# A change to a kernel

A Trainium2 kernel in raw Bass. Each change is traced through the code before it is run; then its result is given, and at the end why.

## The inputs

From the reference program:

~~~python
D_MODEL = 1024
BATCH = 1
SEQ = 256
DEPTH = 1
D_MIX = D_MODEL
D_ATT = D_MIX // 2
ATT_HEAD_DIM = 64
ATT_HEADS = D_ATT // ATT_HEAD_DIM
D_MLSTM = D_MIX - D_ATT
MLSTM_HEADS = 4
MLSTM_HEAD_DIM = D_MLSTM // MLSTM_HEADS
IN_WIDTH = 3 * D_ATT + 4 * D_MLSTM + 2 * MLSTM_HEADS
MOBA_BLOCK = 256
MOBA_TOPK = 3
MOBA_Q_CHUNK = 32
ROPE_THETA = 10000.0
MLSTM_CHUNK = 128
CONV_WIDTH = 4
N_GROUPS = 4
EXPERTS_PER_GROUP = 8
N_EXPERTS = N_GROUPS * EXPERTS_PER_GROUP
TOP_K_EXPERTS = 2
D_EXPERT = 512
MOE_BLOCK_ROWS = 256
NORM_EPS = 1e-6
NEG_INF = -1e30
DEPTH_2 = 2
N_MEM = 256
EPS = 1e-6
SEQ_WIDTH = 2 * D_MODEL
XA_HEADS = 4
XA_HEAD_DIM = D_MODEL // XA_HEADS
XA_WIDTH = XA_HEADS * XA_HEAD_DIM
MIX_WIDTH = SEQ_WIDTH + XA_WIDTH
GLA_HEADS = 4
GLA_DK = (D_MODEL // 2) // GLA_HEADS
GLA_DV = SEQ_WIDTH // GLA_HEADS
GLA_RANK = 16
GLA_TAU = 16.0
GLA_CHUNK = 64
S5_GROUP = 16
S5_GROUPS = SEQ_WIDTH // S5_GROUP
S5_STATE = 64
S5_CHUNK = 128
S5_DT_MIN = 1e-3
S5_DT_MAX = 1e-1
def setup_inputs(seed=0):
    out = dict(first_inputs(seed))
    for name, value in second_inputs(seed + 1).items():
        if name != "x":
            out[name + "_2"] = value
    return out
def setup_inputs(seed=0):
    import zlib
    import numpy as np
    out = dict(_drawn_inputs(seed))
    spreads = {}
    factors = {'norm1_g': 5.428,
     'conv_b': 8.0,
     'attn_out_g': 7.101,
     'mlstm_out_g': 8.0,
     'norm2_g': 3.912,
     'b_rg': 8.0,
     'b_re': 7.808,
     'norm_w_2': 3.109,
     'mem_norm_w_2': 8.0,
     'gla_gate_bias_2': 2.916,
     'gla_out_norm_w_2': 6.811,
     's5_lam_re_2': 200.0,
     's5_b_glu_2': 64.0,
     'final_norm_w_2': 22.489,
     's5_lam_im_2': 25.304,
     's5_log_step_2': 27.68,
     's5_b_re_2': 35.664,
     's5_b_im_2': 35.544,
     's5_c_re_2': 35.08,
     's5_c_im_2': 35.136}
    for name, (base, spread) in spreads.items():
        noise = np.random.default_rng([zlib.crc32(name.encode()), seed]).standard_normal(out[name].shape)
        drawn = base * np.exp(spread * noise) if base else spread * noise
        out[name] = jnp.asarray(drawn.astype(out[name].dtype))
    for name, factor in factors.items():
        out[name] = (out[name] * factor).astype(out[name].dtype)
    return out
~~~

## The kernel

This version passes the check below. Parts that the changes do not touch are left out, as marked.

~~~python
from contextlib import ExitStack
import numpy as np
import concourse.bass as bass
from concourse import mybir
F32 = mybir.dt.float32
I32 = mybir.dt.int32
U32 = mybir.dt.uint32
ALU = mybir.AluOpType
ACT = mybir.ActivationFunctionType
AX = mybir.AxisListType.X
P = 128
TOK = 256
TT = TOK // P
D = 1024
# ... lines 15 to 20 stand in the diff
TWO_PI = 2.0 * np.pi
TWO_PI_A = 6.28125
TWO_PI_B = float(np.float32(int((TWO_PI - TWO_PI_A) * 2 ** 21) / 2 ** 21))
TWO_PI_C = float(np.float32(TWO_PI - TWO_PI_A - TWO_PI_B))
ROUND = 12582912.0
N_ADA, N_IN, N_OUT, N_EXP = 12, 7, 2, 32
# ... lines 27 to 34 stand in the diff
T_S5_OUT = T_GLU + 8
# ... lines 36 to 44 stand in the diff
COLS = {}
_at = 0
for _name, _n in (("c", 8), ("b_ada", 32), ("norm1_g", 8), ("norm2_g", 8), ("conv_w", 32), ("conv_b", 8),
# ... lines 48 to 50 left out
N_COLS = _at
ROWS = {}
_at = 0
for _name, _n in (("b_g1", 1024), ("b_g2", 1024), ("attn_out_g", 512), ("mlstm_out_g", 512), ("norm_f_g", 1024),
                  ("b_router", 36), ("gla_bias", 512), ("gla_out_g", 512), ("final_norm", 1024)):
# ... lines 56 to 58 left out
class Core:
    def __init__(self, nc, ctx, dram):
        self.nc, self.ctx, self.dram = nc, ctx, dram
        self.ring = self.sb("ring", [P, RING, TILE])
        self.const = self.sb("const", [P, N_CONST])
        self.cols = self.sb("cols", [P, N_COLS])
        self.rows = self.sb("rows", [P, N_ROWS])
        self.x = self.sb("x", [P, TT, D])
        self.hT = self.sb("hT", [P, KD, TOK])
# ... lines 68 to 72 left out
        self.ps = ctx.enter_context(nc.psum_tensor("ps", [P, 8, 512], F32))
        self.stage_sems = None
        self.landed = [self.sem(f"weights_landed_{j}") for j in range(RING)]
        self.tile_done = self.sem("tile_done")
        self.stage_sems = []
    def sb(self, name, shape, dt=F32, ctx=None):
        return (ctx or self.ctx).enter_context(self.nc.sbuf_tensor(name, shape, dt))
    def sem(self, name):
        if self.stage_sems is None:
            return self.ctx.enter_context(self.nc.semaphore(name))
        self.stage_sems.append(self.nc.alloc_semaphore(name))
        return self.stage_sems[-1]
# ... lines 85 to 88 left out
    def c(self, name):
        a, b = CONSTS[name]
        return self.const[:, a:b]
# ... lines 92 to 99 left out
    def wait_tile(self, pe, n):
        pe.wait_ge(self.landed[n % RING], 16 * (n // RING + 1))
def bc(ap, axis, n):
    ap = ap.unsqueeze(axis)
    shape = list(ap.shape)
# ... lines 105 to 112 stand in the diff
    body = (n1 - n0) // RING
    if body > 1:
        with sp.Fori(0, body) as i:
            for j in range(RING):
                sp.wait_ge(k.tile_done, i * RING + (n0 + j - (RING - 1)))
                sp.dma_start(k.ring[:, (n0 + j) % RING, :],
                             k.dram["weights"][bass.ds(i * RING + (n0 + j), 1)].rearrange("a p n -> (a p) n")
                             ).then_inc(k.landed[(n0 + j) % RING], 16)
# ... lines 121 to 123 left out
def tm_tile(k, pe, n, lhs, out, k0=0):
# ... lines 125 to 127 left out
        for kk in range(KD):
            last = pe.matmul(out[:, t, :], lhs[:, k0 + kk, t * P:(t + 1) * P], w[:, kk, :],
                             start=(kk == 0), stop=(kk == KD - 1))
    last.then_inc(k.tile_done, 1)
def fm_tile(k, pe, n, rhs, out, k0=0):
# ... lines 133 to 135 left out
        for kk in range(KD):
            last = pe.matmul(out[:, f, :], w[:, kk, f * P:(f + 1) * P], rhs[:, k0 + kk, :],
                             start=(kk == 0), stop=(kk == KD - 1))
    last.then_inc(k.tile_done, 1)
# ... lines 140 to 144 left out
class NormT:
    def __init__(self, k, name, x, ctx, xn):
# ... lines 147 to 149 left out
        self.summed = k.sem(f"{name}_squares_summed")
        self.rstd_ready = k.sem(f"{name}_rstd_ready")
        self.scaled = k.sem(f"{name}_scaled")
        self.turned = k.sem(f"{name}_turned")
        self.done = k.sem(f"{name}_done")
    def act(self, act):
        for t in range(TT):
            act.activation(self.xn[:, t, :], self.x[:, t, :], ACT.Square,
                           accum_out=self.ss[:, t:t + 1]).then_inc(self.summed, 1)
    def pool(self, pool):
        pool.wait_ge(self.summed, TT)
        rsqrt_mean(self.k, pool, self.rstd[:], self.ss[:], D).then_inc(self.rstd_ready, 1)
# ... lines 162 to 169 left out
    def dve_out(self, dve, out, scale, shift=None):
        dve.wait_ge(self.turned, KD)
        src = self.k.ps[:, 0:4, :].rearrange("p b (f t) -> p (b f) t", f=2)
        for f in range(KD):
            dve.tensor_scalar(out[:, f, :], src[:, f, :], scale[:, f:f + 1],
                              None if shift is None else shift[:, f:f + 1], ALU.mult,
                              *(() if shift is None else (ALU.add,))).then_inc(self.done, 1)
# ... lines 177 to 180 left out
    return pool.tensor_tensor(out=out, in0=out, in1=k.c("minus_half")[:, 0:n], op=ALU.pow)
# ... lines 182 to 205 left out
def stage_modulation(k):
    nc, d = k.nc, k.dram
    with ExitStack() as ctx:
# ... lines 209 to 222 left out
        small_in, rows_in, x_in, mem_in, pos_in = (k.sem(s) for s in ("small_in", "rows_in", "x_in", "mem_in", "pos_in"))
        cexp_ready, csil_ready, row_out, angles_ready, tables_ready, cols_done = (
            k.sem(s) for s in ("cexp_ready", "csil_ready", "gate_rows_out", "angles_ready", "tables_ready", "cols_done"))
        mod_ps, row_ps = k.ps[:, 6, :], k.ps[:, 4:6, :]
        with nc.Block() as block:
            @block.sync
            def _(sp):
                sp.dma_start(k.cols[:], d["cols"]).then_inc(small_in, 16)
                sp.dma_start(k.const[:], d["consts"]).then_inc(small_in, 16)
                for n in range(RING):
                    sp.dma_start(k.ring[:, n, :], d["weights"][n]).then_inc(k.landed[n], 16)
                sp.dma_start(pos[:], d["positions"]).then_inc(pos_in, 16)
                sp.dma_start(mem[:], d["mem"]).then_inc(mem_in, 16)
                sp.dma_start(k.x[:], d["x"]).then_inc(x_in, 16)
                sp.dma_start(k.rows[:], d["rows"].partition_broadcast(P)).then_inc(rows_in, 16)
                stream(k, sp, T_ADA, T_ADA + N_ADA)
            @block.scalar
            def _(act):
                act.wait_ge(small_in, 32)
                act.activation(cexp[:], k.col("c", 0, KD), ACT.Exp, scale=-1.0).then_inc(cexp_ready, 1)
                act.wait_ge(mem_in, 16)
                norm_m.act(act)
                act.wait_ge(x_in, 16)
                norm_x.act(act)
                act.wait_ge(angles_ready, 2)
                act.activation(k.sin[:], red[:], ACT.Sin).then_inc(tables_ready, 1)
                act.activation(k.cos[:], redc[:], ACT.Sin).then_inc(tables_ready, 1)
            @block.gpsimd
            def _(pool):
                norm_m.pool(pool)
                norm_x.pool(pool)
            @block.vector
            def _(dve):
# ... lines 256 to 263 left out
                dve.sem_inc(row_out, 1)
# ... lines 265 to 268 left out
                    dve.tensor_scalar(ang[:, t, :], k.c("inv_freq"), posf[:, t:t + 1], None, ALU.mult)
# ... lines 270 to 276 left out
                for half, gate in enumerate(("b_g1", "b_g2")):
                    for j in range(2):
                        dve.wait_ge(k.tile_done, 6 * half + 5 + j)
# ... lines 280 to 321 left out
        def _(sp):
            sp.dma_start(a["w_gate"][:], k.dram["w_gate"]).then_inc(wg_in, 16)
            stream(k, sp, T_IN, T_IN + N_IN)
# ... lines 325 to 465 left out
def stage_conv(k, a):
    nc = k.nc
    with ExitStack() as ctx:
        acc = k.sb("conv_acc", [P, KD, TOK], ctx=ctx)
# ... lines 470 to 481 left out
            def _(pool):
                pool.memset(q4[:], 0.0).then_inc(arow, 1)
# ... lines 484 to 556 left out
            def _(pe):
                pe.wait_ge(m_ready, 1)
                pe.wait_ge(e_ready, 1)
                for t in range(TT):
                    last = pe.transpose(k.ps[:, t, 0:P], q4[:, t * P:(t + 1) * P], k.c("ident"))
                last.then_inc(quads_ready, 1)
def stage_mlstm(k, a):
    nc = k.nc
    with ExitStack() as ctx:
# ... lines 566 to 571 left out
        a_bc, masked, d_exp, s_raw, s_ready, kt, kw_ready, c_done, c_out, num0, num1, inter = (
            k.sem(s) for s in ("a_bc", "d_masked", "d_exp", "s_raw", "s_ready", "k_turned", "kw_ready", "c_done", "c_out",
# ... lines 574 to 579 left out
        acc = lambda i, h: k.ps[:, i + h // 2, 256 * (h % 2):256 * (h % 2) + 129]
# ... lines 581 to 609 left out
            def _(act):
                act.wait_ge(masked, 1)
                for h in range(4):
                    for t in range(TT):
                        s = slice(t * P, (t + 1) * P)
                        last = act.activation(dm[:, h, s], dm[:, h, s], ACT.Exp, bias=b_col(h, t))
                last.then_inc(d_exp, 1)
# ... lines 617 to 621 left out
                    last = dve.tensor_tensor(dm[:, :, s], abc[:, :, s], bc(k.c("causal_t"), 1, 4), ALU.add)
# ... lines 623 to 655 left out
def stage_out_projection(k, a):
    nc = k.nc
    with ExitStack() as ctx:
# ... lines 659 to 666 left out
        squares, rstd_ready, sig_exp, mix_ready, mix_turned, mixT_ready, x_ready, logits, router_in = (
            k.sem(s) for s in ("mix_squares", "head_rstd_ready", "sig_exp", "mix_ready", "mix_turned", "mixT_ready",
                               "x_ready", "logits_done", "router_in"))
        tps = k.ps[:, 0:4, :].rearrange("p b (f t) -> p (b f) t", f=2)
        groups = ((0, 512, 64, 0, 8, "attn_out_g"), (512, 1024, 128, 8, 12, "mlstm_out_g"))
        with nc.Block() as block:
# ... lines 673 to 679 stand in the diff
                act.wait_ge(x_ready, 1)
                norm.act(act)
            @block.gpsimd
# ... lines 683 to 688 left out
                    last = pool.tensor_tensor(out=rstd[:, t, :], in0=rstd[:, t, :], in1=k.c("minus_half")[:, 0:12],
                                              op=ALU.pow)
# ... lines 691 to 693 left out
            def _(dve):
# ... lines 695 to 717 left out
                for n in range(N_OUT):
                    dve.wait_ge(k.tile_done, T_OUT + n + 1)
# ... lines 720 to 728 left out
            def _(pe):
# ... lines 730 to 735 left out
                pe.wait_ge(norm.done, KD)
                pe.wait_ge(router_in, 16)
                for t in range(TT):
                    for kk in range(KD):
                        last = pe.matmul(k.ps[:, 4 + t, 0:36], k.hT[:, kk, t * P:(t + 1) * P], w_router[:, kk, :],
# ... lines 741 to 764 stand in the diff
                dve.drain()
                dve.tensor_copy(g8[:, :, 0:4], a["logits"][:, :, 0:4])
                dve.drain()
# ... lines 768 to 770 left out
                for t in range(TT):
                    dve.max_index(gi[:, t, :], gm[:, t, :], g8[:, t, :])
                    dve.tensor_scalar(ge[:, t, :], a["logits"][:, t, 0:4], gm[:, t, 0:1], None, ALU.subtract)
                dve.drain()
# ... lines 775 to 781 stand in the diff
                                      a["logits"][:, t, 4:36].rearrange("p (g e) -> p g e", g=4),
                                      bc(gmask[:, t, :], 2, 8), ALU.mult)
                dve.drain()
                dve.tensor_scalar(gmask[:], gmask[:], -NEG, NEG, ALU.mult, ALU.add)
# ... lines 786 to 790 left out
                for t in range(TT):
                    dve.max(et[:, t, :], em[:, t, :])
                dve.drain()
                for t in range(TT):
                    dve.max_index(ei[:, t, :], et[:, t, :], em[:, t, :])
# ... lines 796 to 801 stand in the diff
                dve.drain()
                dve.tensor_tensor(w1[:], w1[:], gs[:], ALU.mult)
                dve.drain()
                dve.reciprocal(w1[:], w1[:])
                dve.drain()
# ... lines 807 to 878 stand in the diff
        xn = k.sb("xn2", [P, TT, D], ctx=ctx)
        f = NormT(k, "norm_f", k.x, ctx, xn)
        g = NormT(k, "gla_norm", k.x, ctx, xn)
        x_ready, x_normed = k.sem("moe_added"), k.sem("x_normed")
        with nc.Block() as block:
            @block.vector
            def _(dve):
                dve.tensor_tensor(a["moe"][:], a["moe"][:], bc(k.row("b_g2"), 1, TT), ALU.mult)
                dve.drain()
                dve.tensor_tensor(k.x[:], k.x[:], a["moe"][:], ALU.add).then_inc(x_ready, 1)
# ... lines 889 to 897 left out
            def _(act):
                act.wait_ge(x_ready, 1)
                f.act(act)
                act.wait_ge(x_normed, 1)
                g.act(act)
            @block.gpsimd
            def _(pool):
                f.pool(pool)
                g.pool(pool)
            @block.tensor
            def _(pe):
                g.pe(pe)
def first_block(k):
    stage_modulation(k)
    with ExitStack() as ctx:
        a = {
# ... lines 914 to 918 left out
            "gate_rows": k.sb("gate_rows", [4, 2, TOK], ctx=ctx),
            "a_rows": k.sb("a_rows", [4, TOK], ctx=ctx),
            "gcol": k.sb("gcol", [P, TT, P], ctx=ctx),
# ... lines 922 to 933 stand in the diff
        stage_first_end(k, a)
def stage_tiles(k, name, first, specs, sp_extra=None, pe_extra=None, dve_extra=None):
    outs = {e: k.sem(f"{name}_out_{e}") for e in ("dve", "act")}
    nth = [sum(s[3] == spec[3] for s in specs[:m + 1]) for m, spec in enumerate(specs)]
    with k.nc.Block() as block:
        @block.sync
        def _(sp):
            if sp_extra:
                sp_extra(sp)
            stream(k, sp, first, first + len(specs))
        @block.tensor
        def _(pe):
            for m, (kind, src, k0, _engine, _write) in enumerate(specs):
                if m >= 3:
                    pe.wait_ge(outs[specs[m - 3][3]], nth[m - 3])
                if kind == "tm":
                    tm_tile(k, pe, first + m, src, pair(k, m), k0)
                else:
                    fm_tile(k, pe, first + m, src, pair_fm(k, m), k0)
            if pe_extra:
                pe_extra(pe)
        def write_out(engine, which):
            for m, (kind, _src, _k0, owner, write) in enumerate(specs):
                if owner == which:
                    engine.wait_ge(k.tile_done, first + m + 1)
                    write(engine, pair(k, m) if kind == "tm" else pair_fm(k, m)).then_inc(outs[which], 1)
        @block.vector
        def _(dve):
            write_out(dve, "dve")
            if dve_extra:
                dve_extra(dve)
        @block.scalar
        def _(act):
            write_out(act, "act")
# ... lines 968 to 976 left out
def stage_gla_gate(k, a):
    with ExitStack() as ctx:
# ... lines 979 to 983 left out
        r_done, rT_ready, g_pre, abs_ready, log_ready, g_ready, cum_done, exp_done, dec_ready, turned = (
            k.sem(s) for s in ("r_done", "rT_ready", "g_pre", "g_abs_ready", "g_log_ready", "g_ready", "cum_done",
                               "decay_exp_done", "decayed", "gla_turned"))
        q, key = a["qk"][:, :, 0:512], a["qk"][:, :, 512:1024]
        with k.nc.Block() as block:
# ... lines 989 to 1011 left out
            def _(act):
# ... lines 1013 to 1020 left out
                act.activation(a["decay"][:], k.ps[:, 6, 0:16], ACT.Exp).then_inc(exp_done, 1)
            @block.vector
            def _(dve):
# ... lines 1024 to 1035 left out
                dve.wait_ge(exp_done, 1)
# ... lines 1037 to 1043 left out
def stage_gla(k, a):
    HT = TOK // 2
    with ExitStack() as ctx:
# ... lines 1047 to 1049 left out
        att_done, att_ready, upd_done, state_ready, tile_out, o_ready, o_copied, summed, rstd_ready, o_normed, turned, gated = (
            k.sem(s) for s in ("att_done", "att_ready", "state_update_done", "state_ready", "o_tile_out", "o_ready",
# ... lines 1052 to 1055 left out
        with k.nc.Block() as block:
            @block.tensor
            def _(pe):
# ... lines 1059 to 1078 left out
                for t in range(TT):
# ... lines 1080 to 1090 left out
                    last.then_inc(o_ready, 1) if t else pe.sem_inc(o_ready, 1)
# ... lines 1092 to 1131 left out
            def _(act):
                act.wait_ge(tile_out, 1)
                act.wait_ge(o_copied, 1)
                for t in range(TT):
                    for h in range(4):
                        i = 4 * t + h
                        act.activation(junk[:], v[:, t, h * 512:(h + 1) * 512], ACT.Square,
                                       accum_out=ss[:, i:i + 1]).then_inc(summed, 1)
                        act.drain()
            @block.gpsimd
            def _(pool):
                pool.wait_ge(summed, 8)
                rsqrt_mean(k, pool, rstd[:], ss[:], 512).then_inc(rstd_ready, 1)
def stage_memory_attention(k, a, name):
    with ExitStack() as ctx:
# ... lines 1147 to 1150 left out
        scored, max_ready, exp_done, p_ready, turned, pT_ready, out_done = (
# ... lines 1152 to 1178 left out
            def _(act):
                act.wait_ge(max_ready, 1)
                for i in range(8):
                    last = act.activation(p[:, i, :], s_ps[:, i, :], ACT.Exp, bias=mx[:, i:i + 1], scale=1.0 / 16.0,
                                          accum_out=rs[:, i:i + 1])
                last.then_inc(exp_done, 1)
# ... lines 1185 to 1203 left out
def gla_layer(k):
    with ExitStack() as ctx:
        sb = lambda n, s: k.sb(n, s, ctx=ctx)
        a = {"zT": sb("gla_zT", [P, 24, TOK])}
        with ExitStack() as mid:
            sm = lambda n, s: k.sb(n, s, ctx=mid)
            a |= {"xqT": sm("gla_xqT", [P, 8, TOK]), "kmT": sm("gla_kmT", [P, 8, TOK]), "vm": sm("gla_vm", [P, TT, 1024])}
            with ExitStack() as inner:
# ... lines 1212 to 1215 left out
                def load(sp):
                    sp.dma_start(a["w_rank"][:], k.dram["w_rank"]).then_inc(low_in, 16)
                    sp.dma_start(a["w_up"][:], k.dram["w_up"]).then_inc(low_in, 16)
                    sp.wait_ge(low_in, 32)
# ... lines 1220 to 1241 left out
        def _(act):
            norm.act(act)
        @block.gpsimd
        def _(pool):
            norm.pool(pool)
        @block.vector
        def _(dve):
            norm.dve_scale(dve)
            norm.dve_out(dve, k.hT, gain)
        @block.tensor
        def _(pe):
            norm.pe(pe)
# ... lines 1254 to 1256 left out
        sb = lambda name, w: k.sb(name, [P, w], ctx=ctx)
# ... lines 1258 to 1265 left out
            def _(sp):
                for dst, name in ((lr, "lam_re_f"), (li, "lam_im_f"), (ls, "log_step_f"), (lrs, "lam_re_s"),
                                  (lis, "lam_im_s"), (lss, "log_step_s")):
                    sp.dma_start(dst[:], k.dram[name]).then_inc(lam_in, 16)
            @block.scalar
            def _(act):
                act.wait_ge(lam_in, 96)
                act.activation(dt[:], ls[:], ACT.Exp)
                act.activation(lss[:], lss[:], ACT.Exp).then_inc(dt_ready, 1)
                act.wait_ge(args_ready, 1)
                act.activation(mag[:], mag[:], ACT.Exp)
                act.activation(a["decay"][:], a["decay"][:], ACT.Exp)
                act.activation(s[:], th[:], ACT.Sin)
                act.activation(c[:], c[:], ACT.Sin).then_inc(trig_ready, 1)
# ... lines 1280 to 1316 left out
def stage_s5_scan(k, a):
    with ExitStack() as ctx:
        sb = lambda name, s: k.sb(name, s, ctx=ctx)
# ... lines 1320 to 1325 left out
        bb_ready, bu_done, u_staged, frac_ready, trig, x_ready, y_done, y_out = (
            k.sem(f"s5_{x}") for x in ("b_bar_ready", "bu_done", "u_staged", "frac_ready", "trig", "x_ready", "y_done", "y_out"))
        iota = bc(k.c("iota256"), 1, 4)
        with k.nc.Block() as block:
            @block.sync
            def _(sp):
                with sp.Fori(0, 8) as i:
                    for j in range(2):
                        f = i * 2 + j
                        sp.wait_ge(y_out, i * 2 + (1 + j))
                        sp.dma_start(braw[:, j], k.dram["s5_b"][bass.ds(f, 1)].rearrange("a p c s -> (a p) c s")).then_inc(bc_in[j], 16)
                        sp.dma_start(craw[:, j], k.dram["s5_c"][bass.ds(f, 1)].rearrange("a p q c h -> (a p) q c h")).then_inc(bc_in[j], 16)
# ... lines 1338 to 1358 left out
            def _(pe):
                with pe.Fori(0, 8) as i:
                    for j in range(2):
# ... lines 1362 to 1374 left out
                        last.then_inc(y_done, 1)
            @block.scalar
            def _(act):
                with act.Fori(0, 8) as i:
                    for j in range(2):
                        act.wait_ge(frac_ready, i * 2 + (1 + j))
                        act.activation(sin[:], frac[:], ACT.Sin, scale=6.2831845)
                        act.activation(cos[:], ang[:], ACT.Sin, scale=-6.2831845, bias=a["half_pi"][:]).then_inc(trig, 1)
            @block.vector
            def _(dve):
                dve.sem_inc(y_out, 2)
                with dve.Fori(0, 8) as i:
                    for j in range(2):
                        dve.tensor_tensor(ang[:], bc(a["turns"][:, bass.ds(i * 8 + 4 * j, 4)], 2, TOK), iota, ALU.mult)
                        dve.tensor_copy(a["u_stage"][:, j, :], a["uT"][:, bass.ds(i * 2 + j, 1), :].rearrange("p a t -> p (a t)")).then_inc(u_staged, 1)
# ... lines 1390 to 1421 left out
                        dve.wait_ge(y_done, i * 2 + (1 + j))
                        u = a["uT"][:, bass.ds(i * 2 + j, 1), :].rearrange("p a t -> p (a t)")
                        dve.scalar_tensor_tensor(out=u, in0=u, scalar=k.cols[:, bass.ds(i * 2 + (COLS["s5_d"][0] + j), 1)],
                                                 in1=k.ps[:, 4 + j, 0:TOK], op0=ALU.mult, op1=ALU.add).then_inc(y_out, 1)
def stage_glu_gate(k, a):
    sig_ready, gated = k.sem("sig_ready"), k.sem("y_gated")
    with k.nc.Block() as block:
        @block.scalar
        def _(act):
            for f in range(16):
                act.activation(a["glu"][:, f, :], a["glu"][:, f, :], ACT.Sigmoid, bias=k.col("s5_b_glu", f)).then_inc(sig_ready, 1)
        @block.vector
        def _(dve):
            z = a["zT"][:, 0:16, :]
            dve.tensor_tensor(z, z, a["uT"][:], ALU.mult)
            dve.wait_ge(sig_ready, 16)
            dve.drain()
            dve.tensor_tensor(z, z, a["glu"][:], ALU.mult)
# ... lines 1440 to 1442 left out
        def _(act):
            act.activation(a["uT"][:], a["uT"][:], ACT.Gelu_apprx_tanh)
# ... lines 1445 to 1457 left out
                def _(dve):
                    dve.memset(a["half_pi"][:], float(np.pi / 2))
# ... lines 1460 to 1487 left out
            def _(act):
                norm.act(act)
            @block.gpsimd
            def _(pool):
                norm.pool(pool)
            @block.vector
            def _(dve):
                dve.wait_ge(norm.rstd_ready, 1)
                for t in range(TT):
                    dve.scalar_tensor_tensor(out=k.x[:, t, :], in0=k.x[:, t, :], scalar=norm.rstd[:, t:t + 1],
                                             in1=k.row("final_norm"), op0=ALU.mult, op1=ALU.mult)
# ... lines 1499 to 1507 left out
def store(k, out):
    stored = k.sem("stored")
    with k.nc.Block() as block:
        @block.sync
        def _(sp):
            sp.dma_start(out.rearrange("a (t p) d -> p (a t) d", p=P), k.x[:]).then_inc(stored, 16)
            sp.wait_ge(stored, 16)
def constants():
    c = np.zeros((P, N_CONST), np.float32)
    p = np.arange(P)
    def put(name, value):
        a, b = CONSTS[name]
        c[:, a:b] = np.asarray(value, np.float32).reshape(P, -1)
    put("ident", np.eye(P))
    q = p[:, None, None] + P * np.arange(TT)[None, :, None]
# ... lines 1523 to 1529 stand in the diff
    put("one_hot4", hot)
    same = p[:, None] // 64 == p[None, :] // 64
    put("chunk_tri", same & (p[:, None] <= p[None, :]))
    put("chunk_suffix", same & (p[:, None] > p[None, :]))
# ... lines 1534 to 1539 stand in the diff
    def feature(v):
        v = v.reshape(16, 8, 1, -1)
        return np.broadcast_to(v, (16, 8, 16, v.shape[-1])).transpose(1, 2, 0, 3).reshape(P, -1)
# ... lines 1543 to 1558 left out
def kernel(**inputs):
# ... lines 1560 to 1562 left out
    def wide(w, rows=1024, width=512):
# ... lines 1564 to 1570 left out
    groups = [
        ada, wide(w_in[:, :3584]), wide(g["w_out"][0]),
        np.stack([g["w1"][0].reshape(N_EXP, KD, P, 512).transpose(0, 2, 1, 3).reshape(N_EXP, P, TILE),
                  g["w3"][0].reshape(N_EXP, KD, P, 512).transpose(0, 2, 1, 3).reshape(N_EXP, P, TILE),
                  g["w2"][0].reshape(N_EXP, 4, P, 1024).transpose(0, 2, 1, 3).reshape(N_EXP, P, TILE)],
                 axis=1).reshape(3 * N_EXP, P, TILE),
# ... lines 1577 to 1582 stand in the diff
        return v.reshape(n, P).T
    cols = np.zeros((P, N_COLS), np.float32)
    def put_col(name, value):
# ... lines 1586 to 1596 left out
    put_col("s5_d", by_feature(g["s5_d_2"][0], 16))
    put_col("s5_b_glu", by_feature(g["s5_b_glu_2"][0], 16))
    put_col("b_gate", g["b_gate"][0].reshape(2, 4).T)
# ... lines 1600 to 1606 stand in the diff
        "w_router": np.concatenate([g["w_rg"][0], g["w_re"][0]], axis=1).reshape(KD, P, 36).transpose(1, 0, 2),
        "w_rank": gla[:, 3072:3088].reshape(KD, P, 16).transpose(1, 0, 2), "w_up": g["gla_w_gate_up_2"][0],
        **s5_arrays(g),
    }
    nc = bacc.Bacc("TRN2", target_bir_lowering=False, num_devices=1)
    fed, dram = {}, {}
    for name, value in arrays.items():
        fed[f"in_{name}"] = np.ascontiguousarray(value)
        dram[name] = nc.dram_tensor(f"in_{name}", value.shape, mybir.dt.from_np(value.dtype), kind="ExternalInput").ap()
# ... lines 1616 to 1618 left out
~~~

## The check

Each version is built for the chip and then run in the instruction-level simulator with its race detector on. The run must end, and the outputs must be finite and agree with the reference within bounds. A version can fail by a data race, a semaphore race, a deadlock, NaN or inf, wrong values, a read of memory that it has not written, or a refusal by the build. The simulator fills memory that was never written with NaN and refuses most reads of bytes that still belong to an earlier tile.

## Change 1, to the kernel above

~~~diff
--- before.py
+++ after.py
@@ -15,6 +15,7 @@
 KD = D // P
 EPS = 1e-6
 NEG = -1e30
+SLOTS = 64
 RING = 3
 TILE = 4096
 PI = 3.1415925
@@ -27,8 +28,7 @@
 T_ADA = 0
 T_IN = T_ADA + N_ADA
 T_OUT = T_IN + N_IN
-T_MOE = T_OUT + N_OUT
-T_GLA = T_MOE + 3 * N_EXP
+T_GLA = T_OUT + N_OUT
 T_GLA_OUT = T_GLA + 18
 T_S5 = T_GLA_OUT + 6
 T_GLU = T_S5 + 16
@@ -36,9 +36,10 @@
 T_END = T_S5_OUT + 6
 CONSTS = {}
 _at = 0
-for _name, _n in (("ident", 128), ("causal", 512), ("causal_t", 128), ("inv_freq", 32), ("iota32", 32),
+for _name, _n in (("ident", 128), ("causal", 512), ("causal_t", 128), ("inv_freq", 32), ("iota64", 64),
                   ("one_hot4", 512), ("chunk_tri", 128), ("chunk_suffix", 128), ("chunk_ind", 2),
-                  ("iota256", 256), ("minus_half", 16)):
+                  ("iota256", 256), ("minus_half", 16),
+                  ("before", 128), ("ones", 128), ("slot_limits", 3)):
     CONSTS[_name] = (_at, _at + _n)
     _at += _n
 N_CONST = _at
@@ -105,8 +106,9 @@
     shape[axis] = n
     return ap.broadcast_to(shape)
 def stream(k, sp, used_from, used_to):
-    n0, n1 = max(used_from, 1) + RING - 1 if used_from else RING, min(used_to + RING, T_END)
-    n0 = used_from + RING
+    n0, n1 = used_from + RING, min(used_to + RING, T_END)
+    if used_to < T_GLA:
+        n1 = min(n1, T_GLA)
     def load(n, j):
         sp.wait_ge(k.tile_done, n - (RING - 1))
         sp.dma_start(k.ring[:, j, :], k.dram["weights"][n]).then_inc(k.landed[j], 16)
@@ -673,7 +675,9 @@
             @block.sync
             def _(sp):
                 sp.dma_start(w_router[:], k.dram["w_router"]).then_inc(router_in, 16)
-                stream(k, sp, T_OUT, T_OUT + N_OUT)
+                for j in range(RING):
+                    sp.wait_ge(k.tile_done, T_GLA - RING + j + 1)
+                    sp.dma_start(k.ring[:, j, :], k.dram["experts"][j]).then_inc(a["expert_landed"][j], 16)
             @block.scalar
             def _(act):
                 act.activation(sig[:], a["o_m"][:], ACT.Exp, scale=-1.0).then_inc(sig_exp, 1)
@@ -741,24 +745,31 @@
                                          start=(kk == 0), stop=(kk == KD - 1))
                 last.then_inc(logits, 1)
 def stage_route(k, a):
-    nc = k.nc
     with ExitStack() as ctx:
-        g8 = k.sb("g8", [P, TT, 8], ctx=ctx)
-        gm = k.sb("g_top", [P, TT, 8], ctx=ctx)
-        gi = k.sb("g_idx", [P, TT, 8], U32, ctx=ctx)
-        gf = k.sb("g_idx_f", [P, TT, 8], ctx=ctx)
-        ge = k.sb("g_exp", [P, TT, 4], ctx=ctx)
-        gs = k.sb("g_sum", [P, TT], ctx=ctx)
-        gmask = k.sb("g_mask", [P, TT, 4], ctx=ctx)
-        em = k.sb("e_masked", [P, TT, 32], ctx=ctx)
-        et = k.sb("e_top", [P, TT, 8], ctx=ctx)
-        ei = k.sb("e_idx", [P, TT, 8], U32, ctx=ctx)
-        ef = k.sb("e_idx_f", [P, TT, 8], ctx=ctx)
-        dl = k.sb("e_gap", [P, TT], ctx=ctx)
-        w1 = k.sb("w_first", [P, TT], ctx=ctx)
-        w2 = k.sb("w_second", [P, TT], ctx=ctx)
-        gap_ready, exp_done = k.sem("gap_ready"), k.sem("route_exp_done")
-        with nc.Block() as block:
+        sb = lambda name, s, dt=F32: k.sb(name, s, dt, ctx=ctx)
+        g8, gm, gi, gf = sb("g8", [P, TT, 8]), sb("g_top", [P, TT, 8]), sb("g_idx", [P, TT, 8], U32), sb("g_idx_f", [P, TT, 8])
+        ge, gs, gmask = sb("g_exp", [P, TT, 4]), sb("g_sum", [P, TT]), sb("g_mask", [P, TT, 4])
+        em, et = sb("e_masked", [P, TT, 32]), sb("e_top", [P, TT, 8])
+        ei, ef = sb("e_idx", [P, TT, 8], U32), sb("e_idx_f", [P, TT, 8])
+        dl, w1, w2 = sb("e_gap", [P, TT]), sb("w_first", [P, TT]), sb("w_second", [P, TT])
+        is1, is2, chosen = sb("is_first", [P, TT, 32]), sb("is_second", [P, TT, 32]), sb("chosen", [P, TT, 32])
+        over, most = sb("over", [P, 3]), sb("most", [P, 1])
+        gap_ready, exp_done, chosen_ready, ranked, h_turned = (
+            k.sem(s) for s in ("gap_ready", "route_exp_done", "chosen_ready", "ranked", "h_turned_back"))
+        with k.nc.Block() as block:
+            @block.tensor
+            def _(pe):
+                for t in range(TT):
+                    for f in range(KD):
+                        last = pe.transpose(k.ps[:, 2 * t + f // 4, (f % 4) * P:(f % 4 + 1) * P],
+                                            k.hT[:, f, t * P:(t + 1) * P], k.c("ident"))
+                last.then_inc(h_turned, 1)
+                pe.wait_ge(chosen_ready, 1)
+                pe.matmul(k.ps[:, 4, 0:32], k.c("before"), chosen[:, 0, :], start=True, stop=True)
+                pe.matmul(k.ps[:, 4, 32:64], k.c("before"), chosen[:, 1, :], start=True, stop=False)
+                pe.matmul(k.ps[:, 4, 32:64], k.c("ones"), chosen[:, 0, :], start=False, stop=True)
+                pe.matmul(k.ps[:, 5, 0:32], k.c("ones"), chosen[:, 0, :], start=True, stop=False)
+                pe.matmul(k.ps[:, 5, 0:32], k.c("ones"), chosen[:, 1, :], start=False, stop=True).then_inc(ranked, 1)
             @block.vector
             def _(dve):
                 dve.memset(g8[:], -3e38)
@@ -775,7 +786,7 @@
                 dve.tensor_copy(gf[:], gi[:])
                 dve.drain()
                 for t in range(TT):
-                    dve.tensor_scalar(gmask[:, t, :], k.c("iota32")[:, 0:4], gf[:, t, 0:1], None, ALU.is_equal)
+                    dve.tensor_scalar(gmask[:, t, :], k.c("iota64")[:, 0:4], gf[:, t, 0:1], None, ALU.is_equal)
                 dve.drain()
                 for t in range(TT):
                     dve.tensor_tensor(em[:, t, :].rearrange("p (g e) -> p g e", g=4),
@@ -796,6 +807,12 @@
                 dve.tensor_tensor(dl[:], et[:, :, 1], et[:, :, 0], ALU.subtract).then_inc(gap_ready, 1)
                 dve.drain()
                 dve.tensor_copy(ef[:], ei[:])
+                dve.drain()
+                for t in range(TT):
+                    dve.tensor_scalar(is1[:, t, :], k.c("iota64")[:, 0:32], ef[:, t, 0:1], None, ALU.is_equal)
+                    dve.tensor_scalar(is2[:, t, :], k.c("iota64")[:, 0:32], ef[:, t, 1:2], None, ALU.is_equal)
+                dve.drain()
+                dve.tensor_tensor(chosen[:], is1[:], is2[:], ALU.add).then_inc(chosen_ready, 1)
                 dve.wait_ge(exp_done, 1)
                 dve.tensor_reduce(gs[:], ge[:], AX, ALU.add)
                 dve.tensor_scalar(w1[:], dl[:], 1.0, None, ALU.add)
@@ -807,72 +824,178 @@
                 dve.tensor_tensor(w2[:], w1[:], dl[:], ALU.mult)
                 dve.drain()
                 for t in range(TT):
-                    dve.tensor_scalar(a["comb"][:, t, :], k.c("iota32"), ef[:, t, 0:1], w1[:, t:t + 1], ALU.is_equal, ALU.mult)
-                    dve.tensor_scalar(em[:, t, :], k.c("iota32"), ef[:, t, 1:2], w2[:, t:t + 1], ALU.is_equal, ALU.mult)
-                dve.drain()
-                dve.tensor_tensor(a["comb"][:], a["comb"][:], em[:], ALU.add)
-                dve.memset(a["moe"][:], 0.0)
+                    dve.tensor_scalar(is1[:, t, :], is1[:, t, :], w1[:, t:t + 1], None, ALU.mult)
+                    dve.tensor_scalar(is2[:, t, :], is2[:, t, :], w2[:, t:t + 1], None, ALU.mult)
+                dve.drain()
+                dve.tensor_tensor(a["comb"][:, :, 0:N_EXP], is1[:], is2[:], ALU.add)
+                dve.wait_ge(ranked, 1)
+                r = a["rank"][:, :, 0:N_EXP]
+                dve.scalar_tensor_tensor(out=r, in0=k.ps[:, 4, 0:64].rearrange("p (t e) -> p t e", t=TT), scalar=1.0,
+                                         in1=chosen[:], op0=ALU.add, op1=ALU.mult)
+                dve.tensor_reduce(most[:], k.ps[:, 5, 0:32], AX, ALU.max)
+                dve.drain()
+                dve.tensor_scalar(r, r, -1.0, None, ALU.add)
+                dve.tensor_tensor(over[:], most[:].broadcast_to([P, 3]), k.c("slot_limits"), ALU.is_gt)
+                dve.drain()
+                dve.tensor_scalar(a["rank"][:, :, N_EXP:N_EXP + 1], a["rank"][:, :, 0:1], -float(SLOTS), None, ALU.add)
+                dve.tensor_copy(a["comb"][:, :, N_EXP:N_EXP + 1], a["comb"][:, :, 0:1])
+                dve.tensor_reduce(most[:], over[:], AX, ALU.add)
+                dve.drain()
+                dve.tensor_scalar(a["passes"][:], most[:], 1.0, None, ALU.add)
             @block.scalar
             def _(act):
                 act.wait_ge(gap_ready, 1)
                 act.activation(ge[:], ge[:], ACT.Exp)
                 act.activation(dl[:], dl[:], ACT.Exp).then_inc(exp_done, 1)
+                act.wait_ge(h_turned, 1)
+                act.copy(a["h2"][:], k.ps[:, 0:4, :].rearrange("p (t b) c -> p t (b c)", t=TT))
 def stage_experts(k, a):
-    nc = k.nc
     with ExitStack() as ctx:
-        gate = k.sb("gate", [P, 4, TOK], ctx=ctx)
-        act_t = k.sb("act_t", [P, 4, TOK], ctx=ctx)
-        silu_done, a_ready, y_done, y_out = (k.sem(s) for s in ("silu_done", "act_ready", "y_done", "y_out"))
-        h1, h3 = (k.ps[:, 2 * i:2 * i + 2, :].rearrange("p b (f t) -> p (b f) t", f=2) for i in range(2))
-        y = k.ps[:, 4:8, :].rearrange("p (n t) c -> p n t c", n=2)
-        t0 = T_MOE // RING
-        with nc.Block() as block:
+        sb = lambda name, s: k.sb(name, s, ctx=ctx)
+        sel, selw = sb("sel", [P, TT, SLOTS]), sb("sel_weighted", [P, TT, SLOTS])
+        selT = sb("selT", [SLOTS, 2, TOK])
+        xg = sb("x_gathered", [P, KD, SLOTS])
+        gate, act_t = sb("gate", [P, 4, SLOTS]), sb("act_t", [P, 4, SLOTS])
+        y = sb("y_slots", [SLOTS, D])
+        names = ("sel_ready", "xg_done", "xg_ready", "silu_done", "act_ready", "selT_done", "selT_ready", "scattered",
+                 "y_ready", "moe_zeroed", "moe_summed")
+        sel_ready, xg_done, xg_ready, silu_done, act_ready, selT_done, selT_ready, scattered, y_ready, zeroed, summed = (
+            k.sem(n) for n in names)
+        done, landed = a["expert_tile_done"], a["expert_landed"]
+        acc = k.ps[:, 0:4, :].rearrange("p (t n) c -> p t n c", t=TT)
+        xg_ps = k.ps[:, 4, :].rearrange("p (f s) -> p f s", f=KD)
+        h1, h3 = (k.ps[:, 5, 256 * i:256 * i + 256].rearrange("p (f s) -> p f s", f=4) for i in range(2))
+        selT_ps = k.ps[0:SLOTS, 5, 0:TOK]
+        y_ps = k.ps[0:SLOTS, 6:8, :]
+        def passes(eng):
+            return eng.value_load(a["passes"][0:1, 0:1], min_val=1, max_val=TOK // SLOTS)
+        with k.nc.Block() as block:
             @block.sync
             def _(sp):
-                stream(k, sp, T_MOE, T_GLA)
+                n_pass = passes(sp)
+                def load(step, e):
+                    for j in range(RING):
+                        sp.wait_ge(done, step * 3 + j)
+                        sp.dma_start(k.ring[:, j, :],
+                                     k.dram["experts"][bass.ds(e * 3 + j, 1)].rearrange("a p n -> (a p) n")
+                                     ).then_inc(landed[j], 16)
+                with sp.Fori(0, n_pass) as p:
+                    with sp.Fori(1, N_EXP) as e:
+                        load(p * N_EXP + e, e)
+                    with sp.If(p < n_pass - 1):
+                        for j in range(RING):
+                            sp.wait_ge(done, p * (3 * N_EXP) + (3 * N_EXP + j))
+                            sp.dma_start(k.ring[:, j, :], k.dram["experts"][j]).then_inc(landed[j], 16)
+                for j in range(RING):
+                    sp.wait_ge(done, n_pass * (3 * N_EXP) + j)
+                    sp.dma_start(k.ring[:, j, :], k.dram["weights"][T_GLA + j]).then_inc(k.landed[j], 16)
             @block.tensor
             def _(pe):
-                with pe.Fori(0, N_EXP) as e:
-                    for j, out in ((0, h1), (1, h3)):
-                        pe.wait_ge(k.landed[j], e * 16 + 16 * (t0 + 1))
-                        pe.wait_ge(a_ready, e + 1)
-                        w = k.ring[:, j, :].rearrange("p (k n) -> p k n", k=KD)
-                        for f in range(4):
-                            for kk in range(KD):
-                                last = pe.matmul(out[:, f, :], w[:, kk, f * P:(f + 1) * P], k.hT[:, kk, :],
-                                                 start=(kk == 0), stop=(kk == KD - 1))
-                        last.then_inc(k.tile_done, 1)
-                    pe.wait_ge(k.landed[2], e * 16 + 16 * (t0 + 1))
-                    pe.wait_ge(a_ready, e + 2)
-                    pe.wait_ge(y_out, e + 1)
-                    w = k.ring[:, 2, :].rearrange("p (k n) -> p k n", k=4)
-                    for n in range(2):
+                n_pass = passes(pe)
+                def gather():
+                    for f in range(KD):
                         for t in range(TT):
-                            for f in range(4):
-                                last = pe.matmul(y[:, n, t, :], act_t[:, f, t * P:(t + 1) * P], w[:, f, n * 512:(n + 1) * 512],
-                                                 start=(f == 0), stop=(f == 3))
-                    last.then_inc(k.tile_done, 1)
+                            last = pe.matmul(xg_ps[:, f, :], a["h2"][:, t, f * P:(f + 1) * P], sel[:, t, :],
+                                             start=(t == 0), stop=(t == TT - 1))
+                    last.then_inc(xg_done, 1)
+                def turn_selection():
+                    for t in range(TT):
+                        last = pe.transpose(selT_ps[:, t * P:(t + 1) * P], selw[:, t, :], k.c("ident"))
+                    last.then_inc(selT_done, 1)
+                def scatter(b, start=False, stop=False):
+                    for t in range(TT):
+                        for n in range(2):
+                            last = pe.matmul(acc[:, t, n, :], selT[:, b, t * P:(t + 1) * P], y[:, n * 512:(n + 1) * 512],
+                                             start=start, stop=stop, skip_group_check=True)
+                    return last
+                pe.wait_ge(zeroed, 1)
+                pe.sem_inc(done, 2)
+                scatter(1, start=True)
+                pe.wait_ge(sel_ready, 1)
+                gather()
+                turn_selection()
+                with pe.Fori(0, n_pass) as p:
+                    with pe.Fori(0, N_EXP // 2) as i:
+                        for b in range(2):
+                            s = p * N_EXP + i * 2 + b
+                            pe.wait_ge(xg_ready, s + 1)
+                            pe.wait_ge(selT_ready, s + 1)
+                            for j, out in ((0, h1), (1, h3)):
+                                pe.wait_ge(landed[j], s * 16 + 16)
+                                w = k.ring[:, j, :].rearrange("p (k n) -> p k n", k=KD)
+                                for f in range(4):
+                                    for kk in range(KD):
+                                        last = pe.matmul(out[:, f, :], w[:, kk, f * P:(f + 1) * P], xg[:, kk, :],
+                                                         start=(kk == 0), stop=(kk == KD - 1))
+                                last.then_inc(done, 1)
+                            pe.wait_ge(sel_ready, s + 2)
+                            gather()
+                            pe.wait_ge(y_ready, s + 1)
+                            scatter(1 - b).then_inc(scattered, 1)
+                            pe.wait_ge(act_ready, s + 2)
+                            turn_selection()
+                            pe.wait_ge(landed[2], s * 16 + 16)
+                            w = k.ring[:, 2, :].rearrange("p (k n) -> p k n", k=4)
+                            for n in range(2):
+                                for f in range(4):
+                                    last = pe.matmul(y_ps[:, n, :], act_t[:, f, :], w[:, f, n * 512:(n + 1) * 512],
+                                                     start=(f == 0), stop=(f == 3))
+                            last.then_inc(done, 1)
+                pe.wait_ge(y_ready, n_pass * N_EXP + 1)
+                scatter(1, stop=True).then_inc(summed, 1)
             @block.scalar
             def _(act):
-                with act.Fori(0, N_EXP) as e:
-                    act.wait_ge(k.tile_done, e * 3 + T_MOE + 1)
-                    act.wait_ge(a_ready, e + 1)
-                    act.activation(gate[:], h1, ACT.Silu).then_inc(silu_done, 1)
+                n_pass = passes(act)
+                act.wait_ge(zeroed, 1)
+                act.wait_ge(selT_done, 1)
+                act.copy(selT[:, 0, :], selT_ps[:]).then_inc(selT_ready, 1)
+                with act.Fori(0, n_pass) as p:
+                    with act.Fori(0, N_EXP // 2) as i:
+                        for b in range(2):
+                            s = p * N_EXP + i * 2 + b
+                            act.wait_ge(done, s * 3 + 3)
+                            act.wait_ge(act_ready, s + 1)
+                            act.activation(gate[:], h1, ACT.Silu).then_inc(silu_done, 1)
+                            act.wait_ge(scattered, s + 1)
+                            act.wait_ge(selT_done, s + 2)
+                            act.copy(selT[:, 1 - b, :], selT_ps[:]).then_inc(selT_ready, 1)
+                            act.wait_ge(done, s * 3 + 5)
+                            act.copy(y[:].rearrange("p (n c) -> p n c", n=2), y_ps[:]).then_inc(y_ready, 1)
             @block.vector
             def _(dve):
-                dve.sem_inc(a_ready, 1)
-                dve.sem_inc(y_out, 1)
-                with dve.Fori(0, N_EXP) as e:
-                    dve.wait_ge(silu_done, e + 1)
-                    dve.wait_ge(k.tile_done, e * 3 + T_MOE + 2)
-                    dve.tensor_tensor(act_t[:], gate[:], h3, ALU.mult).then_inc(a_ready, 1)
-                    dve.wait_ge(k.tile_done, e * 3 + T_MOE + 3)
+                n_pass = passes(dve)
+                def select(e):
                     for t in range(TT):
-                        for n in range(2):
-                            o = a["moe"][:, t, n * 512:(n + 1) * 512]
-                            last = dve.scalar_tensor_tensor(out=o, in0=y[:, n, t, :], in1=o, op0=ALU.mult, op1=ALU.add,
-                                                            scalar=a["comb"][:, t, bass.ds(e, 1)])
-                    last.then_inc(y_out, 1)
+                        r = a["rank"][:, t, e]
+                        dve.tensor_scalar(sel[:, t, :], k.c("iota64"), r, None, ALU.is_equal)
+                        last = dve.tensor_scalar(selw[:, t, :], k.c("iota64"), r, a["comb"][:, t, e], ALU.is_equal, ALU.mult)
+                    return last
+                dve.memset(y[:], 0.0)
+                dve.memset(selT[:], 0.0)
+                dve.drain()
+                dve.sem_inc(zeroed, 1)
+                dve.sem_inc(y_ready, 1)
+                dve.sem_inc(act_ready, 1)
+                select(slice(0, 1)).then_inc(sel_ready, 1)
+                dve.wait_ge(xg_done, 1)
+                dve.tensor_copy(xg[:], xg_ps[:]).then_inc(xg_ready, 1)
+                with dve.Fori(0, n_pass) as p:
+                    with dve.Fori(0, N_EXP // 2) as i:
+                        for b in range(2):
+                            s = p * N_EXP + i * 2 + b
+                            dve.wait_ge(xg_done, s + 1)
+                            dve.wait_ge(selT_done, s + 1)
+                            select(bass.ds(i * 2 + (b + 1), 1)).then_inc(sel_ready, 1)
+                            dve.wait_ge(silu_done, s + 1)
+                            dve.wait_ge(done, s * 3 + 4)
+                            dve.tensor_tensor(act_t[:], gate[:], h3, ALU.mult).then_inc(act_ready, 1)
+                            dve.wait_ge(xg_done, s + 2)
+                            dve.tensor_copy(xg[:], xg_ps[:]).then_inc(xg_ready, 1)
+                    dve.drain()
+                    dve.tensor_scalar(a["rank"][:], a["rank"][:], -float(SLOTS), None, ALU.add)
+                    dve.drain()
+                dve.wait_ge(summed, 1)
+                dve.tensor_copy(a["moe"][:].rearrange("p t (n c) -> p t n c", n=2), acc[:])
 def stage_first_end(k, a):
     nc = k.nc
     with ExitStack() as ctx:
@@ -922,12 +1045,17 @@
             "mix": k.sb("mix", [P, TT, D], ctx=ctx),
             "logits": k.sb("logits", [P, TT, 36], ctx=ctx),
         }
+        a["expert_landed"] = [k.sem(f"expert_landed_{j}") for j in range(RING)]
+        a["expert_tile_done"] = k.sem("expert_tile_done")
         stage_in_projection(k, a)
         stage_attention(k, a)
         stage_conv(k, a)
         stage_mlstm(k, a)
         stage_out_projection(k, a)
-        a["comb"] = k.sb("comb", [P, TT, 32], ctx=ctx)
+        a["comb"] = k.sb("comb", [P, TT, N_EXP + 1], ctx=ctx)
+        a["rank"] = k.sb("rank", [P, TT, N_EXP + 1], ctx=ctx)
+        a["passes"] = k.sb("passes", [P, 1], I32, ctx=ctx)
+        a["h2"] = k.sb("h2", [P, TT, D], ctx=ctx)
         a["moe"] = k.sb("moe", [P, TT, D], ctx=ctx)
         stage_route(k, a)
         stage_experts(k, a)
@@ -1523,7 +1651,7 @@
     put("causal", np.where(np.arange(TOK)[None, None, :] <= q, 0.0, NEG))
     put("causal_t", np.where(p[:, None] <= p[None, :], 0.0, NEG))
     put("inv_freq", np.tile(np.float32(10000.0) ** (-np.arange(32, dtype=np.float32) / np.float32(32)), (P, 1)))
-    put("iota32", np.tile(np.arange(32), (P, 1)))
+    put("iota64", np.tile(np.arange(64), (P, 1)))
     hot = np.zeros((P, 4, P))
     for h in range(4):
         hot[h, h] = 1.0
@@ -1534,6 +1662,9 @@
     put("chunk_ind", p[:, None] // 64 == np.arange(2)[None, :])
     put("iota256", np.tile(np.arange(TOK), (P, 1)))
     put("minus_half", np.full((P, 16), -0.5))
+    put("before", p[:, None] < p[None, :])
+    put("ones", np.ones((P, P)))
+    put("slot_limits", np.tile(SLOTS * np.arange(1, 4), (P, 1)))
     return c
 def s5_arrays(g):
     lam_re, lam_im, step = g["s5_lam_re_2"][0], g["s5_lam_im_2"][0], g["s5_log_step_2"][0]
@@ -1577,6 +1708,7 @@
         wide(gla[:, :3072]), wide(gla[:, 3088:]), kv[0], wide(g["w_out_2"][0]),
         wide(g["s5_w_in_2"][0]), kv[1], wide(g["s5_w_glu_2"][0]), wide(g["w_out_2"][1]),
     ]
+    experts = groups.pop(3)
     weights = np.concatenate(groups, axis=0)
     assert weights.shape[0] == T_END
     def by_feature(v, n):
@@ -1600,7 +1732,7 @@
     rows = np.concatenate([b_ada[2], b_ada[5], g["attn_out_g"][0], g["mlstm_out_g"][0], g["norm_f_g"], g["b_rg"][0],
                            g["b_re"][0], g["gla_gate_bias_2"][0], g["gla_out_norm_w_2"][0], g["final_norm_w_2"]])
     arrays = {
-        "weights": weights, "cols": cols, "rows": rows, "consts": constants(),
+        "weights": weights, "experts": experts, "cols": cols, "rows": rows, "consts": constants(),
         "positions": g["positions"].reshape(TT, P).T,
         "x": g["x"].reshape(TT, P, D).transpose(1, 0, 2), "mem": g["mem_2"].reshape(TT, P, D).transpose(1, 0, 2),
         "w_gate": w_in[:, 3584:].reshape(KD, P, 8).transpose(1, 0, 2),
~~~

### Trace

**Step 1. Hunks in order.**
- Constants: `SLOTS = 64`; `T_MOE` goes, so `T_GLA = T_OUT + N_OUT` = 12 + 7 + 2 = 21. `iota32` becomes `iota64`; `before`, `ones`, `slot_limits` are added.
- `stream`: `n1` is capped at `T_GLA` for the early stages.
- `stage_out_projection`: SP loads three expert tiles into the ring, on `expert_landed[j]`.
- `stage_route`: PE block (banks 0-5), new tiles `is1`, `is2`, `chosen`, `over`, `most`; outputs `rank`, `passes`, `h2`, a 33-column `comb`.
- `stage_experts`: rewritten; `acc` in banks 0-3, `xg_ps` bank 4, `h1`, `h3` and `selT_ps` all bank 5, `y_ps` banks 6-7; eleven new semaphores.
- `first_block`: two semaphore groups and new tiles. Host: constants, and `experts` as its own array.

**Step 2. Does the ring numbering survive without the 96 tiles?** The input stage has `n0` = 15 and `n1` = min(22, 21) = 21, so tiles 15 to 20 load. The modulation stage loads 3 to 14. Slot 0 last held tile 18; SP waits `T_GLA - RING + j + 1` = 19, 20, 21 before loading experts, and the matching tiles are consumed by then. Each `k.landed[j]` has 7 increments of 16 after tile 20. The later load of `T_GLA + j` makes 8, and `wait_tile(21)` asks for 16 * (21 // 3 + 1) = 128. Slot 21 % 3 is 0. `tile_done` stays at 21. The counts agree.

**Step 3. Routing.** `chosen` is 0 or 1. `before` holds p < column, so bank 4 gives the exclusive rank; the `ones` product adds tile 0's count to tile 1. Group 32:64 starts with `start=True` after group 0:32 has finished, and only bits are cleared. (rank + 1) * chosen - 1 gives -1 for tokens not chosen. DVE reads banks 4 and 5 after `ranked`, when PE has no further instruction in the block. ACT reads banks 0-3 after `h_turned`, while PE writes 4 and 5 only. Drains stand between each dependent DVE pair, including those before `N_EXP:N_EXP + 1` and `passes`. Column 32 of `rank` is expert 0 shifted by 64, which is the next pass's first selection. A token that was not chosen holds -1, -65 and so on, and matches no slot.

**Step 4. Expert semaphores by hand.** PE adds 2 to `done` first. At step s, before any tile, `done` = 3s + 2; h1 makes 3s + 3, h3 3s + 4, y 3s + 5.
- s = 0: ACT waits 3 for h1, DVE 4 for h3, ACT 5 for y. SP's load for step 1 waits 3, 4, 5, each after its slot is consumed. `landed[j]` needs 16 and has it from the projection stage.
- s = 1: `landed` needs 32, supplied by `load(1, 1)`. Middle s = 16: h1 makes 51, and ACT waits 16 * 3 + 3 = 51.
- s = 31, one pass: y makes 98. SP's tail waits 96, 97, 98. With a second pass, `load` continues at step 32 through the `If`.
`y_ready` is incremented by DVE once and then by ACT; ACT's first increment needs `done` ≥ 5, behind PE's `wait_ge(y_ready, 1)`, so the two cannot be confused. No cycle appears: gather s+1 needs `sel_ready` s + 2, which needs `xg_done` and `selT_done` of the step before, both already issued by PE.

**Step 5. SBUF reuse.** `xg` is rewritten after `xg_done` ≥ s + 2, and that gather follows h1 and h3 in PE order. `sel` and `selw` are rewritten after `xg_done` and `selT_done` ≥ s + 1. `selT[:, 1 - b]` is rewritten after `scattered` ≥ s + 1. `y` is rewritten at `done` ≥ 3s + 5, later than the scatter that read it. `act_t` at step s + 1 waits 3s + 7, past y of step s. `gate` waits `act_ready` ≥ s + 1. The zero fills of `y` and `selT` are drained before `zeroed`. These close.

**Step 6. Accumulators across the loop.** `acc[:, t, n, :]` is a whole bank for each (t, n), 512 fp32. `scatter(1, start=True)` multiplies zeros and opens each bank; every other `start=True` goes to banks 4-7, so no zero region reaches banks 0-3. The final `scatter(1, stop=True)` uses slot 1, which step 31 (b = 1) selected. `summed` then orders DVE's read.

**Step 7. Bank 5, three tenants.** `h1` is columns 0-255 of bank 5, `h3` columns 256-511 of the same bank, both on 128 partitions. Previously h1 was in banks 0-1 and h3 in banks 2-3. What separates ACT's read of h1 from PE's write of h3?
- PE: `for j, out in ((0, h1), (1, h3))`. After h1's last matmul it does `last.then_inc(done, 1)`, then waits only `landed[1]` ≥ 16s + 16, then issues 32 matmuls into h3.
- ACT: `act.wait_ge(done, s * 3 + 3)`, then `act.wait_ge(act_ready, s + 1)`, then `act.activation(gate[:], h1, ACT.Silu)`.

At s = 0, `done` reaches 3 as h1 ends. `act_ready` already holds 1 from DVE's `sem_inc`. `landed[1]` was filled by a load begun in an earlier stage, so PE typically goes straight to h3. ACT reads bank 5, all quadrants, while PE writes bank 5, all quadrants. PE does not wait on `silu_done`, and ACT does not wait for `done` ≥ 3s + 4. The Trainium skill's PSUM page states that two engines on one bank and quadrant at once raise `PSUM_COLLISION` even at disjoint columns, and that colliding reads mostly return wrong data.

**Step 8. Can any earlier wait order it?** For s = 1, `act_ready` ≥ 2 concerns the previous product; `landed[1]` ≥ 32 could delay h3 through a slow DMA, but nothing ties it to the Silu. So the pair is unordered at each step.

**Step 9. Other bank 5 pairs.** DVE reads h3 after `silu_done` and `done` ≥ 3s + 4; PE's next bank 5 write, `turn_selection`, waits `act_ready` ≥ s + 2, after that read. ACT's copy of `selT_ps` waits `selT_done`, and PE's next h1 waits `selT_ready`. Bank 4 is held by `xg_ready`, banks 6-7 by `y_ready` ≥ s + 2 before the next y. Only the Silu pair is open.

**Step 10. Operands.** Transposes send [128, 64] to 64 partitions; the scatter contracts over 64; DVE and ACT read PSUM, GpSimd does not. DVE writes `passes` as I32 before the block ends and the next block's `value_load` reads. The space total cannot be formed from the printed lines; no refusal is seen.

**Step 11. Weighing.** Routing, counts and SBUF reuse hold. The fault met first is the Silu's read of h1 against h3's matmuls in bank 5, from expert 0 on. Values might come out right if the simulator kept disjoint columns apart, but a race detector that judges by bank should stop there. The forecast is a data race by PSUM bank conflict.

Verdict before the run: it fails with a data race (chance of passing: 14 in 100).

### Result

The version failed with a data race.

~~~text
PsumBankConflict: PSUM bank conflict (core 0): Activation READ(ps) and the earlier PE WRITE(ps) both use PSUM bank 5, partitions 0-31, and nothing orders them: the earlier instruction is PE instruction #767 and engine Activation is only synchronized with PE instructions through #757.
Prior Instruction I-1714 :  PE Matmult out=[dt.float32@ps_set+2880:[[4096, 128], [1, 64]]] in=[dt.float32@x_gathered_set+64:[[512, 128], [1, 64]], dt.float32@ring_set+4736:[[12288, 128], [1, 128]]] start_tensor_calc=False stop_tensor_calc=False tile_size=(128, 128) tile_position=(0, 0) 
Current Instruction I-1932 : ACT Activation wait:S[act_ready]>=R[Activation_tmp_1929] out=[dt.float32@gate_set:[[256, 128], [1, 256]]] in=[dt.float32@ps_set+2560:[[4096, 128], [1, 256]], 0, 1, 0] func=ActivationFunctionType.Silu  update:S[silu_done]++1
~~~

## Trying a fix

Step 7 found this: ACT I-1932 is `act.activation(gate[:], h1, ACT.Silu)` at ps+2560. PE #767 writes ps+2880, column 320 of bank 5, hence h3 (f = 1, kk = 1): ten matmuls past #757, the last one ordered before ACT. PE must wait for `silu_done` before h3.

~~~diff
--- before.py
+++ after.py
@@ -923,4 +923,6 @@
                             for j, out in ((0, h1), (1, h3)):
                                 pe.wait_ge(landed[j], s * 16 + 16)
+                                if j:
+                                    pe.wait_ge(silu_done, s + 1)
                                 w = k.ring[:, j, :].rearrange("p (k n) -> p k n", k=KD)
                                 for f in range(4):
~~~

Silu s raises `silu_done` to s + 1, so h3 follows the read of h1 in every step. No cycle arises: Silu needs `done` at 3s + 3, raised by h1, and `act_ready` at s + 1, for which PE already waited in the step before. Silu s + 1 needs a later h1, so the new wait has no semaphore race. No space is added. The remaining risk is a fault hidden so far, in the runtime `If`, the second pass or the numbers. Chance of passing: 83 in 100.

The patched version passed the check.

The pass confirms that `pe.wait_ge(silu_done, s + 1)` before h3 cures the conflict, as far as the check goes; the patched version was not run on a chip. The overlap of Silu with h3 is given up. "PE must wait" is too strong: raising `act.wait_ge(done, s * 3 + 3)` to `s * 3 + 4` would also order the pair. "PE already waited in the step before" fails at s = 0, where DVE's `dve.sem_inc(act_ready, 1)` supplies the count.

## Why change 1 failed

The deciding rule is on the Trainium skill's PSUM page: two engines in one bank and quadrant at once collide even at disjoint columns, raising an error and mostly corrupting reads; the detector reports the pair because, as its message says, nothing orders the two accesses. In the kernel before the change the wait at the end of `h1` was safe, because `h1` lay in banks 0-1 and `h3` in 2-3. The failing version was not run on a chip; there the two accesses could collide if they overlapped in time.

The trace in hindsight. Steps 7 and 8 decided it. The message confirms their pair; it names no trip, and the first is likely.

Step 4 is false at "`load` continues at step 32 through the `If`": the `If` issues its own `sp.dma_start` for step 32, and `load(p * N_EXP + e, e)` with e from 1 resumes at step 33. Its other counts (51 at s = 16, 98 after s = 31, tail waits 96 to 98) recount correctly. Step 6 misplaces the fill of slot 1 in "which step 31 (b = 1) selected": ACT writes `selT[:, 1 - b, :]`, so slot 1 is filled at step 30 and slot 0 at step 31; slot 1 does hold expert 31's selection, so the conclusion of that step stands.

Step 3's claim of a drain between each dependent pair partly covers lines left out. Step 10 left the space total open; the patched version adds no tile and was built and run, so the space suffices. Its pass showed no second fault behind the first.

To carry over. When a change packs two matmul outputs into the same 32-partition quadrant of one PSUM bank, check that each reader on another engine is ordered against all matmuls into that bank and quadrant, those before it and those after it, not merely those into the columns it reads.
